# A change to a kernel

A Trainium2 kernel in raw Bass. Each change is traced through the code before it is run; then its result is given, and at the end why.

## The inputs

From the reference program:

~~~python
D_MODEL = 1024
BATCH = 1
SEQ = 1024
DEPTH = 1
HEAD_DIM = 64
D_MIX = D_MODEL
D_CONV = D_MIX // 2
D_ATTN = D_MIX - D_CONV
N_HEADS = D_ATTN // HEAD_DIM
CONV_WIDTH = 3
DILATED_BRANCHES = ((128, 1), (512, 4), (2048, 16))
BLOCK = 128
D_FF = ((-(-8 * D_MODEL // 3) + 255) // 256) * 256
D_IN = 3 * D_CONV + 3 * D_ATTN
EPS = 1e-6
N_META = 16
GRID_W = 64
Q_BLOCK = 128
A_HEADS = 8
A_HEAD_DIM = 64
A_QK_WIDTH = A_HEADS * 2 * A_HEAD_DIM
A_V_WIDTH = A_HEADS * 2 * A_HEAD_DIM
B_HEADS = 8
B_KV_HEADS = 2
B_GROUP = B_HEADS // B_KV_HEADS
B_HEAD_DIM = 128
B_Q_WIDTH = B_HEADS * B_HEAD_DIM
B_KV_WIDTH = B_KV_HEADS * B_HEAD_DIM
ROPE_THETA = 10000.0
SPLITS = (A_QK_WIDTH, A_QK_WIDTH, A_V_WIDTH, B_Q_WIDTH, B_KV_WIDTH, B_KV_WIDTH, D_MODEL, D_MODEL)
IN_WIDTH = sum(SPLITS)
N_EXPERTS = 16
EXPERT_FF = 512
CAPACITY_FACTOR = 2
_drawn_inputs = setup_inputs
def setup_inputs(seed=0):
    out = dict(first_inputs(seed))
    for name, value in second_inputs(seed + 1).items():
        if name != "x":
            out[name + "_2"] = value
    return out
def setup_inputs(seed=0):
    import zlib
    import numpy as np
    out = dict(_drawn_inputs(seed))
    spreads = {}
    factors = {'g_mix_2': 4.924,
     'lambda_q1_2': 8.0,
     'lambda_k1_2': 4.605,
     'lambda_q2_2': 4.027,
     'lambda_k2_2': 3.119,
     'g_subln_2': 8.0,
     'g_qnorm_2': 8.0,
     'g_knorm_2': 8.0,
     'g_ffn_2': 5.292}
    for name, (base, spread) in spreads.items():
        noise = np.random.default_rng([zlib.crc32(name.encode()), seed]).standard_normal(out[name].shape)
        drawn = base * np.exp(spread * noise) if base else spread * noise
        out[name] = __import__('jax').numpy.asarray(drawn.astype(out[name].dtype))
    for name, factor in factors.items():
        out[name] = (out[name] * factor).astype(out[name].dtype)
    return out
~~~

## The kernel

This version passes the check below. Parts that the changes do not touch are left out, as marked.

~~~python
from contextlib import ExitStack
import concourse.bass as bass
import numpy as np
from concourse import mybir
F32 = mybir.dt.float32
F32R = mybir.dt.float32r
U32 = mybir.dt.uint32
ALU = mybir.AluOpType
ACT = mybir.ActivationFunctionType
AX = mybir.AxisListType.X
P = 128
D = 1024
KD = D // P
T1 = 1024
META = 16
T2 = T1 + META
CH = 348
TP = 3 * CH
NT = T1 // P
BANK = 512
# ... lines 21 to 23 left out
HD = 64
# ... lines 25 to 35 left out
HB = 128
NE = 16
# ... lines 38 to 45 left out
CREDIT = 1
# ... lines 47 to 52 left out
def host_constants():
# ... lines 54 to 57 left out
    for half in (0, 64):
# ... lines 59 to 67 left out
    half = HB // 2
# ... lines 69 to 78 left out
def build(nc, A, out):
    ctx = ExitStack()
    with ctx:
# ... lines 82 to 86 left out
        def put(name, shape, dt=F32):
            t = at(name, shape, base[0], dt)
            base[0] += -(-size(shape) // 32) * 32
            return t
        class Overlay:
            def __init__(self, start, end):
                self.at, self.end = start, end
            def put(self, name, shape, dt=F32):
                t = at(name, shape, self.at, dt)
                self.at += -(-size(shape) // 32) * 32
                assert self.at <= self.end, (name, self.at, self.end)
                return t
        def sem(name):
            return ctx.enter_context(nc.semaphore(name))
# ... lines 101 to 111 left out
        small = put("small_sb", [P, 64])
# ... lines 113 to 119 left out
        norm0 = base[0]
# ... lines 121 to 124 left out
        xT_at = base[0]
# ... lines 126 to 131 left out
        o = Overlay(scratch, yT_at)
        x_in = o.put("x_in", [P, NT, D])
        meta_in = o.put("meta_in", [META, D])
        o = Overlay(xT_at, yT_at)
# ... lines 136 to 150 left out
        hid = at("hid", [P, NF, T1], xT_at)
        assert xT_at + 4 * NF * T1 <= yT_at
        hid_hi = [at(f"hid_hi{j}", [P, T1], uT_at + j * 8192, F32R) for j in range(4)]
        hid_lo = [at(f"hid_lo{j}", [P, T1], uT_at + j * 8192 + 4096, F32R) for j in range(4)]
        silu1 = sq
        x2T = at("x2T", [P, KD, TP], yT_at)
        oaT = at("oaT", [P, HEADS, TP], xT_at)
        o = Overlay(scratch, top)
        o_tok = o.put("o_tok", [P, NT + 1, D])
        biasH = o.put("biasH", [P, 2 * T1 - P])
# ... lines 161 to 172 stand in the diff
        q_grp = o.put("q_grp", [P, GROUP, T2])
        swapped = o.put("swapped", [P, T2])
        cos = o.put("cos_sb", [P, T2])
        sin = o.put("sin_sb", [P, T2])
        kTb = o.put("kTb", [P, T2])
        Vb = o.put("Vb", [P, NT + 1, HB])
        qs = o.put("qs", [P, T2])
        EB = [o.put(f"EB{j}", [P, T2]) for j in range(2)]
        PTb = [o.put(f"PTb{j}", [P, NT + 1, P]) for j in range(2)]
        o = Overlay(ob_end, top)
        mergedT = o.put("mergedT", [P, KD, TP])
        h_row = [at(f"h_row{j}", [P, D], ring0 + j * 4096) for j in range(2)]
        u_row = [at(f"u_row{j}", [P, D], ring0 + 8192 + j * 4096) for j in range(2)]
        o = Overlay(scratch, top)
# ... lines 187 to 195 left out
        router = o.put("router_sb", [P, KD, NE])
        aff = o.put("aff", [P, NT + 1, NE])
        affT = o.put("affT", [NE, T2])
        best = o.put("best", [NE, 8 * ROUNDS])
        where = o.put("where", [NE, 8 * ROUNDS], U32)
        where_f = o.put("where_f", [NE, 8 * ROUNDS])
        pick = [o.put("pick_a", [P, NE], U32), o.put("pick_b", [REST, NE], U32)]
        pick_g = [o.put("pick_g_a", [P, 1], U32), o.put("pick_g_b", [REST, 1], U32)]
        pick_s = [o.put("pick_s_a", [P, 1], U32), o.put("pick_s_b", [REST, 1], U32)]
        weight = [o.put("weight_a", [P, NE]), o.put("weight_b", [REST, NE])]
        fin = [at(f"fin{j}", [P, D], xT_at + j * 4096) for j in range(NT)]
# ... lines 207 to 209 left out
        PS = ctx.enter_context(nc.psum_tensor("PS", [P, 8, BANK], F32))
        def bank(b, n=BANK, start=0, rows=P):
            return PS[0:rows, b, start:start + n]
        def banks(b, n, width):
            return PS[:, b:b + n, 0:width]
        def wide(b, n, rows=P):
            return PS[0:rows, :, :].rearrange("p b n -> p (b n)")[:, b * BANK:b * BANK + n]
        def thirds(t):
            return t.rearrange("p (n w) -> p n w", w=CH)
        x_keep = nc.dram_tensor("x_keep", (P, KD, TP), F32, kind="Internal").ap()
        h_rows = nc.dram_tensor("h_rows", (T2, D), F32, kind="Internal").ap()
        u_rows = nc.dram_tensor("u_rows", (T2, D), F32, kind="Internal").ap()
        def cols(w, tile):
            return w[bass.ds(tile, 1)].rearrange("a p c n -> p (a c) n")
        lasting = """seen eye_ld const_ld gain_ld lam_ld eps_set pad_set gain_set lam_dot lam_exp lam_done dist_ld keep_st keep_ld as_init""".split()
        first_block = """meta_ld bias_ld x_t x_act x_dve w_ld0 w_ld1 w_rounded w_split w_used n_hi n_lo
# ... lines 226 to 235 stand in the diff
        first_sems = {n: nc.alloc_semaphore(name=n) for n in first_block}
        S.update(first_sems)
        ring_ld = [sem(f"ring_ld{j}") for j in range(6)]
        xin_lds = [sem(f"xin_ld{j}") for j in range(NT)]
        N = {s: sem(f"norm_{s}") for s in ("sq", "acc", "ss", "sd", "r", "h")}
        def load(sp, j, src):
            sp.dma_start(ring[j][:, :, :], src).then_inc(ring_ld[j], 16)
        def norm_root(act, k, width, src, n_banks, w):
# ... lines 244 to 248 left out
            act.activation(sd[:, 0:width].rearrange("p (n w) -> p n w", w=w), banks(0, n_banks, w), ACT.Sqrt,
                           scale=1.0 / D, bias=eps[:, :]).then_inc(N["sd"], 1)
        def norm_total(dve, k, width):
            for c in range(KD):
# ... lines 253 to 255 left out
                else:
                    dve.wait_ge(N["acc"], k * KD + c)
                    dve.tensor_tensor(acc[:, 0:width], acc[:, 0:width], sq[c % 2][:, 0:width], ALU.add).then_inc(N["acc"], 1)
            dve.wait_ge(N["sd"], k + 1)
            dve.reciprocal(rs[:, 0:width], sd[:, 0:width]).then_inc(N["r"], 1)
            dve.wait_ge(N["r"], k + 1)
        def normed(dve, k, dst, src, c, width):
            return dve.scalar_tensor_tensor(dst, src[:, c, 0:width], gains[:, NORM_GAINS[k] + c:NORM_GAINS[k] + c + 1], rs[:, 0:width],
                                            ALU.mult, ALU.mult)
# ... lines 265 to 268 left out
        def norm_split(dve, k, src):
            norm_total(dve, k, T1)
            for c in range(KD + 1):
# ... lines 272 to 275 left out
                if c:
                    dve.wait_ge(S["n_hi"], k * KD + c)
                    dve.tensor_tensor(u_lo[:, c - 1, :], tmp[(c - 1) % 2][:, :], u_hi[:, c - 1, :], ALU.subtract).then_inc(S["n_lo"], 1)
        def norm_round(act, k):
            for c in range(KD):
                act.wait_ge(N["h"], k * KD + c + 1)
                act.activation(u_hi[:, c, :], tmp[c % 2][:, :], ACT.Copy).then_inc(S["n_hi"], 1)
        def seen(engine):
            engine.sem_inc(S["seen"], 1)
        mm = nc.tensor.matmul
# ... lines 286 to 329 left out
        with nc.Block() as block:
# ... lines 331 to 370 left out
            def _(act):
# ... lines 372 to 388 left out
                with act.Fori(0, DCT) as p:
# ... lines 390 to 406 left out
                    def exp(u):
                        nk = (u // 2 + 1) * P
                        act.wait_ge(S["a1_max"], 2 * NS * p + 2 * last_chunk[u // 2] + u % 2 + 1)
                        if u >= 4:
                            act.wait_ge(S["a1_rd"], 16 * p + u - 3)
                        act.activation(E1[u % 4][:, 0:nk], E1[u % 4][:, 0:nk], ACT.Exp, scale=-1.0, bias=small[:, u % 4:u % 4 + 1],
                                       accum_out=small[:, 4 + u % 4:5 + u % 4]).then_inc(S["a1_e"], 1)
# ... lines 414 to 473 left out
            def _(dve):
# ... lines 475 to 493 left out
                with dve.Fori(0, DCT) as p:
                    k0 = p * 3 + 1
# ... lines 496 to 521 left out
                    def scores(s):
                        t, kc = chunks[s]
                        k0, k1 = kc * BANK, min((kc + 1) * BANK, (t + 1) * P)
                        for a in range(2):
                            u = 2 * t + a
                            part, low = small[:, 20 + u % 4:21 + u % 4], small[:, u % 4:u % 4 + 1]
# ... lines 528 to 536 left out
                    def result(u):
                        dve.wait_ge(S["a1_e"], 16 * p + u + 1)
                        dve.reciprocal(small[:, 16 + u % 4:17 + u % 4], small[:, 4 + u % 4:5 + u % 4]).then_inc(S["a1_rd"], 1)
                        dve.wait_ge(S["a1_rd"], 16 * p + u + 1)
                        dve.wait_ge(S["a1_o"], NU * p + last_turn[u] + 1)
                        dve.tensor_scalar(y_tok[:, u // 2, bass.ds(p * P + (u % 2) * HD, HD)], bank(7, HD), small[:, 16 + u % 4:17 + u % 4],
                                          None, ALU.mult).then_inc(S["a1_y"], 1)
# ... lines 544 to 628 left out
            def _(pe):
# ... lines 630 to 649 left out
                with pe.Fori(0, DCT) as p:
# ... lines 651 to 672 left out
                    def scores(s):
                        t, kc = chunks[s]
                        k0, k1 = kc * BANK, min((kc + 1) * BANK, (t + 1) * P)
# ... lines 676 to 776 left out
        with nc.Block() as block:
            @block.sync
            def _(sp):
# ... lines 780 to 835 left out
                for t in range(NT + 1):
                    rows = P if t < NT else META
                    r0 = META + t * P if t < NT else 0
                    sp.wait_ge(S["hr_c"], 2 * (t + 1))
                    sp.dma_start(h_rows[r0:r0 + rows, :], h_row[t % 2][0:rows, :]).then_inc(row_st[t % 2], 16)
                    sp.wait_ge(S["ur_c"], 2 * (t + 1))
# ... lines 842 to 851 left out
                sp.wait_ge(S["ur_t"], 2 * (NT + 1))
                sp.dma_start(g_fin[:, :], A["g_final_2"].rearrange("(a n) -> a n", a=1).broadcast_to([P, D])).then_inc(S["gfin_ld"], 16)
                sp.wait_ge(S["ex_add_a"], 16 * NE)
                sp.wait_ge(S["ex_add_b"], 16 * NE)
# ... lines 856 to 862 left out
            def _(pool):
                pool.wait_ge(S["dist_ld"], 16)
                with pool.Fori(0, HEADS) as h:
                    pool.wait_ge(S["aa_max"], h * (2 * NT + 2) + CREDIT)
                    seen(pool)
                    pool.tensor_scalar(biasH[:, :], biasH[:, :], 0.5, None, ALU.mult).then_inc(S["aa_bias"], 1)
                for g in range(KV):
                    with pool.Fori(0, GROUP) as j:
# ... lines 871 to 873 left out
                        pool.tensor_copy(qs[:, :], q_grp[:, bass.ds(j, 1), :].rearrange("p a n -> p (a n)")).then_inc(S["bb_qs"], 1)
# ... lines 875 to 878 left out
                def gather(e):
                    for r in range(2):
                        pool.tensor_copy(pick_g[r][:, :], pick[r][:, bass.ds(e, 1)]).then_inc(S["ex_pick_g"], 1)
                    pool.wait_ge(S["ex_pick_g"], e * 2 + 2)
                    seen(pool)
                    for r, done in enumerate(("ex_xa", "ex_xb")):
                        pool.indirect_dma_start(xs[r][:, :], None, u_rows, bass.IndirectOffsetOnAxis(ap=pick_g[r][:, :], axis=0)).then_inc(S[done], 16)
                def scatter(e):
                    for r in range(2):
                        pool.tensor_copy(pick_s[r][:, :], pick[r][:, bass.ds(e, 1)]).then_inc(S["ex_pick_s"], 1)
                    pool.wait_ge(S["ex_pick_s"], e * 2 + 2)
                    for r, (rows, done) in enumerate((("ex_ra", "ex_add_a"), ("ex_rb", "ex_add_b"))):
                        pool.wait_ge(S[rows], e * 2 + 2 + CREDIT)
                        seen(pool)
                        pool.indirect_dma_start(h_rows, bass.IndirectOffsetOnAxis(ap=pick_s[r][:, :], axis=0), y_row[r][:, :], None,
                                                compute_op=ALU.add).then_inc(S[done], 16)
# ... lines 895 to 898 left out
                with pool.Fori(0, NE - 1) as e:
                    pool.wait_ge(S["ex_xt"], e * 3 + 3)
                    gather(e + 1)
                    scatter(e)
                scatter(NE - 1)
            @block.scalar
            def _(act):
                act.wait_ge(S["as_init"], 1)
                act.wait_ge(S["keep_st"], 48)
# ... lines 908 to 913 stand in the diff
                    act.wait_ge(S["aa_v"], 3 * h + 3)
                    act.activation(Va[0:META, NT, :], bank(0, P, 0, META), ACT.Copy).then_inc(S["aa_vs"], 1)
                    def take_pt(t):
                        m = P if t < NT else META
                        act.wait_ge(S["aa_t"], 9 * h + t + 1)
                        if t >= 2:
                            act.wait_ge(S["aa_o"], 9 * h + t - 1)
                        act.activation(PTa[t % 2][:, 0:NT, 0:m], wide(5, NT * P).rearrange("p (j n) -> p j n", n=P)[:, :, 0:m], ACT.Copy).then_inc(S["aa_pt"], 1)
                        act.activation(PTa[t % 2][0:META, NT, 0:m], bank(7, m, 256, META), ACT.Copy).then_inc(S["aa_pt9"], 1)
                    def square(t):
                        m = P if t < NT else META
                        act.wait_ge(S["aa_y"], 9 * h + t + 1 + CREDIT)
# ... lines 926 to 944 stand in the diff
                for t in range(NT + 1):
                    m = P if t < NT else META
                    act.wait_ge(S["as_t"], 2 * t + 1)
                    act.activation(oaT[:, 0:4, t * P:t * P + m], bank(4 * (t % 2)).rearrange("p (c n) -> p c n", n=P)[:, :, 0:m], ACT.Copy,
                                   scale=g_heads[:, G_SUBI:G_SUBI + 1]).then_inc(S["as_o"], 1)
                    act.wait_ge(S["as_t"], 2 * t + 2)
                    act.activation(oaT[:, 4:8, t * P:t * P + m], bank(4 * (t % 2) + 1).rearrange("p (c n) -> p c n", n=P)[:, :, 0:m], ACT.Copy,
                                   scale=g_heads[:, G_SUBI:G_SUBI + 1]).then_inc(S["as_o"], 1)
                for g in range(KV):
                    v0, z0 = 3 * g, g * (GROUP + 1)
                    for n in range(2):
                        act.wait_ge(S["ob_v"], v0 + n + 1)
                        act.activation(Vb[:, 4 * n:4 * n + 4, :], bank(6 + n).rearrange("p (t n) -> p t n", n=P), ACT.Copy).then_inc(S["ob_vs"], 1)
                    act.wait_ge(S["ob_v"], v0 + 3)
                    act.activation(Vb[0:META, NT, :], bank(5, P, 0, META), ACT.Copy).then_inc(S["ob_vs"], 1)
                    def raw(n):
# ... lines 961 to 967 left out
                        act.activation(thirds(acc[:, :]), banks(3 * (n % 2), 3, CH), ACT.Copy, scale=gain).then_inc(S["ob_raw"], 1)
                        act.activation(thirds(sq[0][:, :]), banks(3 * (n % 2), 3, CH), ACT.Square).then_inc(S["ob_sq"], 1)
                    def root(n):
# ... lines 971 to 974 left out
                        act.activation(sd[:, 0:T1], wide(6, T1), ACT.Sqrt, scale=1.0 / HB, bias=eps[:, :]).then_inc(S["ob_sd"], 1)
                        act.activation(sd[:, T1:T2], bank(3 * (n % 2) + 2, META, 384), ACT.Sqrt, scale=1.0 / HB, bias=eps[:, :]).then_inc(S["ob_sd"], 1)
# ... lines 977 to 979 left out
                    with act.Fori(0, GROUP) as j:
                        def head(j):
                            return (g * GROUP + j) * 9
                        def take_pt(t):
# ... lines 984 to 987 left out
                            act.activation(PTb[t % 2][:, 0:NT, 0:m], wide(5, NT * P).rearrange("p (j n) -> p j n", n=P)[:, :, 0:m], ACT.Copy).then_inc(S["bb_pt"], 1)
                            act.activation(PTb[t % 2][0:META, NT, 0:m], bank(7, m, 256, META), ACT.Copy).then_inc(S["bb_pt9"], 1)
                        for t in range(NT + 1):
                            m = P if t < NT else META
                            act.wait_ge(S["bb_max"], head(j) + t + 1)
                            act.activation(EB[t % 2][0:m, :], EB[t % 2][0:m, :], ACT.Exp, scale=-1.0, bias=small[0:m, 24 + t % 2:25 + t % 2],
                                           accum_out=small[0:m, 26 + t % 2:27 + t % 2]).then_inc(S["bb_e"], 1)
                            if t >= 1:
                                take_pt(t - 1)
                        take_pt(NT)
                with act.Fori(0, KD) as d:
                    for k, (z, done, used) in enumerate((("mg_ga", "mg_sa", "mg_ma"), ("mg_gb", "mg_sb", "mg_mb"))):
                        act.wait_ge(S[z], d + 1)
                        act.wait_ge(S[used], d + CREDIT)
# ... lines 1002 to 1008 stand in the diff
                    for buf, first, src, done, st in ((h_row, 6, "hr_t", "hr_c", 0), (u_row, 2, "ur_t", "ur_c", 2)):
                        if t >= 2:
                            act.wait_ge(row_st[st + t % 2], 16 * (t // 2))
                        for n in range(2):
                            act.wait_ge(S[src], 2 * t + n + 1)
                            act.activation(buf[t % 2][0:rows, n * BANK:(n + 1) * BANK], bank(first + n, BANK, 0, rows), ACT.Copy).then_inc(S[done], 1)
                act.sem_inc(S["ex_rb"], CREDIT)
                with act.Fori(0, NE) as e:
# ... lines 1017 to 1021 left out
                    for n in range(2):
                        act.wait_ge(S["ex_r"], e * 2 + n + 1)
                        seen(act)
                        act.activation(y_row[1][:, n * BANK:(n + 1) * BANK], bank(5 + n, BANK, 0, REST), ACT.Copy,
                                       scale=weight[1][:, bass.ds(e, 1)]).then_inc(S["ex_rb"], 1)
                for t in range(NT):
                    act.wait_ge(xin_lds[t], 32)
                    act.activation(fin_sq[:, :], fin[t][:, :], ACT.Square, accum_out=fin_s[:, 0, t:t + 1]).then_inc(S["fin_q"], 1)
                    act.wait_ge(S["fin_q"], t + 1)
                    act.activation(fin_s[:, 1, t:t + 1], fin_s[:, 0, t:t + 1], ACT.Sqrt, scale=1.0 / D, bias=eps[:, :]).then_inc(S["fin_sd"], 1)
            @block.vector
            def _(dve):
                for n in ("aa_max", "aa_y", "mg_ma", "mg_mb", "ex_ra"):
                    dve.sem_inc(S[n], CREDIT)
                for n in ("ex_h", "w2_x"):
                    dve.sem_inc(S[n], 2 * CREDIT)
                dve.wait_ge(S["keep_st"], 48)
# ... lines 1039 to 1061 stand in the diff
                            dve.tensor_tensor_reduce(e[0:m, T1:T2], bank(4, META, META * k, m), zero[0:m, :].broadcast_to([m, META]), -1.0, part,
                                                     ALU.add, ALU.min, low).then_inc(S["aa_max"], 1)
                    def combine(t):
# ... lines 1065 to 1070 stand in the diff
                        dve.wait_ge(S["aa_sm"], 27 * h + 3 * t + 2)
# ... lines 1072 to 1088 stand in the diff
                for t in range(NT + 1):
                    m = P if t < NT else META
                    o3 = o_tok[0:m, t, :].rearrange("p (h n) -> p h n", n=P)
                    dve.tensor_tensor(o3, o3, ss2[0:m, t, :].unsqueeze(2).broadcast_to([m, HEADS, P]), ALU.mult).then_inc(S["as_n"], 1)
                dve.wait_ge(S["rope_ld"], 32)
                for g in range(KV):
                    z0 = g * (GROUP + 1)
                    for n in range(GROUP + 1):
# ... lines 1097 to 1103 left out
                        dve.tensor_tensor(sq[1][:, 0:T2], acc[:, 0:T2], cos[:, :], ALU.mult).then_inc(S["ob_m"], 1)
                        dve.wait_ge(S["ob_sd"], 2 * i + 2)
                        dve.reciprocal(rs[:, 0:T2], sd[:, 0:T2]).then_inc(S["ob_r"], 1)
                        dve.wait_ge(S["ob_sw"], i + 1)
                        for k in range(3):
                            w = min(CH, T2 - k * CH)
                            c = slice(k * CH, k * CH + w)
                            if i and k == 0:
                                dve.wait_ge(S["ob_m3"], i)
                            ins = dve.tensor_tensor(swapped[:, c], bank(3 * (n % 2) + k, w), sin[:, c], ALU.mult)
# ... lines 1114 to 1116 left out
                        dve.tensor_tensor(swapped[:, :], swapped[:, :], sq[1][:, 0:T2], ALU.add).then_inc(S["ob_m3"], 1)
                        dve.wait_ge(S["ob_m3"], i + 1)
                        dve.wait_ge(S["ob_r"], i + 1)
                        dve.tensor_tensor(dst, swapped[:, :], rs[:, 0:T2], ALU.mult).then_inc(S["ob_q"], 1)
                    with dve.Fori(0, GROUP) as j:
                        def head(j):
                            return (g * GROUP + j) * 9
                        def scores(t):
                            m = P if t < NT else META
                            e = EB[t % 2]
                            part, low = small[0:m, 28 + t % 2:29 + t % 2], small[0:m, 24 + t % 2:25 + t % 2]
# ... lines 1128 to 1131 left out
                            dve.tensor_tensor_reduce(e[0:m, 0:T1], wide(2 * (t % 2), T1, m), zero[0:m, :].broadcast_to([m, T1]), -1.0, BIG, ALU.add, ALU.min,
                                                     part).then_inc(S["bb_part"], 1)
                            dve.wait_ge(S["bb_part"], head(j) + t + 1)
                            seen(dve)
                            dve.tensor_tensor_reduce(e[0:m, T1:T2], bank(4, META, META * (t % 2), m), zero[0:m, :].broadcast_to([m, META]), -1.0, part,
                                                     ALU.add, ALU.min, low).then_inc(S["bb_max"], 1)
                        def divide(t):
# ... lines 1139 to 1141 left out
                            dve.reciprocal(r, small[0:m, 26 + t % 2:27 + t % 2]).then_inc(S["bb_rd"], 1)
                            dve.wait_ge(S["bb_rd"], head(j) + t + 1)
                            dve.tensor_scalar(EB[t % 2][0:m, :], EB[t % 2][0:m, :], r, None, ALU.mult).then_inc(S["bb_p"], 1)
                        def result(t):
                            m = P if t < NT else META
                            dve.wait_ge(S["bb_o"], head(j) + t + 1)
                            dve.tensor_copy(obT[:, bass.ds(g * GROUP + j, 1), t * P:t * P + m].rearrange("p a n -> p (a n)"), bank(7, m)).then_inc(S["bb_ob"], 1)
                        for t in range(NT + 1):
                            scores(t)
                            if t >= 2:
                                result(t - 2)
                            divide(t)
                        result(NT - 1)
                        result(NT)
                dve.memset(oaT[:, :, T2:TP], 0.0).then_inc(S["pad_set"], 1)
                dve.memset(obT[:, :, T2:TP], 0.0).then_inc(S["pad_set"], 1)
                with dve.Fori(0, KD) as d:
                    m = mergedT[:, bass.ds(d, 1), :].rearrange("p a (n w) -> p (a n) w", w=CH)
                    dve.wait_ge(S["mg_sa"], d + 1)
                    dve.wait_ge(S["mg_ya"], d + 1)
                    dve.tensor_tensor(m, thirds(sq[0][:, :]), banks(3, 3, CH), ALU.mult).then_inc(S["mg_ma"], 1)
                    dve.wait_ge(S["mg_sb"], d + 1)
                    dve.wait_ge(S["mg_yb"], d + 1)
                    dve.tensor_tensor(thirds(acc[:, :]), thirds(sq[1][:, :]), banks(3, 3, CH), ALU.mult).then_inc(S["mg_mb"], 1)
                    dve.wait_ge(S["mg_mb"], d + 1 + CREDIT)
                    dve.wait_ge(S["mg_ma"], d + 1 + CREDIT)
                    dve.tensor_tensor(m, m, thirds(acc[:, :]), ALU.add).then_inc(S["mg_tmp"], 1)
                dve.wait_ge(S["keep_ld"], 48)
                with dve.Fori(0, KD // 2) as i:
                    for j in range(2):
                        dve.wait_ge(S["w2_z"], 2 * i + j + 1)
# ... lines 1173 to 1200 stand in the diff
                    dve.wait_ge(S["tk_max"], r + 1)
                    dve.max_index(where[:, e8], best[:, e8], affT[:, :]).then_inc(S["tk_idx"], 1)
                    if r < ROUNDS - 1:
                        dve.wait_ge(S["tk_idx"], r + 1)
                        dve.match_replace(affT[:, :], best[:, e8], affT[:, :], -1.0).then_inc(S["tk_rep"], 1)
                        dve.wait_ge(S["tk_rep"], r + 1)
                dve.wait_ge(S["tk_idx"], ROUNDS)
                dve.tensor_copy(where_f[:, :], where[:, :]).then_inc(S["tk_f"], 1)
                dve.wait_ge(S["tk_t"], 1)
                for r, rows in enumerate((P, REST)):
                    dve.tensor_copy(pick[r][:, :], bank(0, NE, 2 * r * NE, rows)).then_inc(S["tk_c"], 1)
                    dve.tensor_copy(weight[r][:, :], bank(0, NE, (2 * r + 1) * NE, rows)).then_inc(S["tk_c"], 1)
                dve.wait_ge(S["tk_c"], 4)
                with dve.Fori(0, NE) as e:
# ... lines 1215 to 1217 left out
                    for j in range(EK):
                        dve.wait_ge(S["ex_s"], e * EK + j + 1)
                        dve.wait_ge(S["ex_u"], e * EK + j + 1)
                        dve.tensor_tensor(hidT[:, j, :], silu_e[j % 2][:, :], bank(4 + 2 * (j % 2), CAP), ALU.mult).then_inc(S["ex_h"], 1)
# ... lines 1222 to 1225 left out
                    for n in range(2):
                        dve.wait_ge(S["ex_r"], e * 2 + n + 1)
                        dve.tensor_scalar(y_row[0][:, n * BANK:(n + 1) * BANK], bank(3 + n), weight[0][:, bass.ds(e, 1)], None, ALU.mult).then_inc(S["ex_ra"], 1)
                dve.wait_ge(S["gfin_ld"], 16)
                for t in range(NT):
                    dve.wait_ge(S["fin_sd"], t + 1)
                    dve.reciprocal(fin_s[:, 2, t:t + 1], fin_s[:, 1, t:t + 1]).then_inc(S["fin_r"], 1)
                    dve.wait_ge(S["fin_r"], t + 1)
                    dve.scalar_tensor_tensor(fin[t][:, :], fin[t][:, :], fin_s[:, 2, t:t + 1], g_fin[:, :], ALU.mult, ALU.mult).then_inc(S["fin_o"], 1)
            @block.tensor
            def _(pe):
# ... lines 1237 to 1239 left out
                with pe.Fori(0, HEADS) as h:
                    pe.wait_ge(ring_ld[0], 16 * h + 16 * before[0] + 16)
                    project(ring[0], uT, 0, 3, CH).then_inc(S["aa_q"], 1)
                    pe.wait_ge(ring_ld[1], 16 * h + 16 * before[1] + 16)
                    project(ring[1], uT, 3, 3, CH).then_inc(S["aa_k"], 1)
                    pe.wait_ge(ring_ld[2], 16 * h + 16 * before[2] + 16)
                    for n in range(3):
                        if n == 1:
# ... lines 1248 to 1253 stand in the diff
                                last = mm(bank(6 + n if n < 2 else 0, P, (t % 4) * P, m), uT[:, c, t * P:t * P + m], ring[2][:, c, :],
                                          start=(c == 0), stop=(c == KD - 1))
                        last.then_inc(S["aa_v"], 1)
# ... lines 1257 to 1274 stand in the diff
                        pe.wait_ge(S["aa_c"], 9 * h + t + 1)
                        if m < P:
                            seen(pe)
                        for j in range(NT):
                            turn(bank(5 + j // 4, m, (j % 4) * P), e[0:m, j * P:(j + 1) * P], m)
                        if t >= 1:
                            pe.wait_ge(S["aa_y"], 9 * h + t + CREDIT)
                            if m < P:
                                seen(pe)
                        turn(bank(7, m, 256, META), e[0:m, T1:T2], m).then_inc(S["aa_t"], 1)
                    def values(t):
                        m = P if t < NT else META
                        pe.wait_ge(S["aa_pt"], 9 * h + t + 1)
                        pe.wait_ge(S["aa_pt9"], 9 * h + t + 1)
                        for j in range(NT):
                            mm(bank(7, P, 0, m), PTa[t % 2][:, j, 0:m], Va[:, j, :], start=(j == 0), stop=False)
                        mm(bank(7, P, 0, m), PTa[t % 2][0:META, NT, 0:m], Va[0:META, NT, :], start=False, stop=True).then_inc(S["aa_o"], 1)
# ... lines 1292 to 1299 left out
                for t in range(NT + 1):
                    m = P if t < NT else META
                    pe.wait_ge(S["as_n"], t + 1)
                    for half in range(2):
                        if t >= 2:
                            pe.wait_ge(S["as_o"], 2 * (t - 2) + half + 1)
# ... lines 1306 to 1310 left out
                for g in range(KV):
# ... lines 1312 to 1322 left out
                    def normed(n):
# ... lines 1324 to 1332 left out
                        mm(bank(first + 2, META, 384), ones[:, :], sq[0][:, T1:T2], start=True, stop=True).then_inc(S["ob_ss"], 1)
# ... lines 1334 to 1338 left out
                    for n in range(GROUP + 1):
# ... lines 1340 to 1348 left out
                        project(ring[5 if n else 4], uT, 3 * (n % 2), 3, CH).then_inc(S["ob_z"], 1)
# ... lines 1350 to 1352 left out
                    with pe.Fori(0, GROUP) as j:
                        def head(j):
                            return (g * GROUP + j) * 9
                        def scores(t):
# ... lines 1357 to 1366 left out
                            mm(bank(4, META, META * (t % 2), m), qs[:, t * P:t * P + m], kTb[:, T1:T2], start=True, stop=True).then_inc(S["bb_s"], 1)
                        def turn_probs(t):
# ... lines 1369 to 1378 left out
                            turn(bank(7, m, 256, META), EB[t % 2][0:m, T1:T2], m).then_inc(S["bb_t"], 1)
                        def values(t):
# ... lines 1381 to 1385 left out
                            mm(bank(7, m), Vb[0:META, NT, :], PTb[t % 2][0:META, NT, 0:m], start=False, stop=True).then_inc(S["bb_o"], 1)
# ... lines 1387 to 1397 left out
                with pe.Fori(0, KD) as d:
                    for k, (src, z, first, free) in enumerate(((uT, "mg_ga", 0, None), (oaT, "mg_ya", 3, "mg_mb"), (uT, "mg_gb", 0, "mg_sa"), (obT, "mg_yb", 3, "mg_ma"))):
# ... lines 1400 to 1408 left out
                        project(ring[k], src, first, 3, CH).then_inc(S[z], 1)
                before = [KV, KV * GROUP]
                pe.wait_ge(S["mg_tmp"], KD)
                with pe.Fori(0, KD // 2) as i:
                    for j in range(2):
                        pe.wait_ge(ring_ld[4 + j], 16 * i + 16 * before[j] + 16)
                        pe.wait_ge(S["w2_x"], 2 * i + j - 1 + 2 * CREDIT)
                        project(ring[4 + j], mergedT, 3 * j, 3, CH).then_inc(S["w2_z"], 1)
                norm_sum(pe, 3, 3, CH)
                pe.wait_ge(S["router_ld"], 16)
                pe.wait_ge(N["h"], 4 * KD)
                for t in range(NT + 1):
                    m = P if t < NT else META
                    for c in range(KD):
                        last = mm(bank(0, NE, t * NE, m), uT[:, c, t * P:t * P + m], router[:, c, :], start=(c == 0), stop=(c == KD - 1))
                last.then_inc(S["lg_z"], 1)
                def rows(t):
                    m = P if t < NT else META
                    for src, first, done, free in ((xT, 6, "hr_t", "hr_c"), (uT, 2, "ur_t", "ur_c")):
                        for n in range(2):
                            if t:
                                pe.wait_ge(S[free], 2 * (t - 1) + n + 1)
                            for c in range(4):
                                last = turn(bank(first + n, P, c * P, m), src[:, 4 * n + c, t * P:t * P + m])
# ... lines 1433 to 1439 stand in the diff
                    if t in (3, 7, 8):
                        last.then_inc(S["lg_t"], 1)
                for t in range(3, NT + 1):
                    rows(t)
                pe.wait_ge(S["tk_f"], 1)
                for r, (c, n) in enumerate(((0, P), (P, REST))):
                    for k, src in enumerate((where_f, best)):
                        last = turn(bank(0, NE, (2 * r + k) * NE, n), src[:, c:c + n], NE)
                last.then_inc(S["tk_t"], 1)
                pe.wait_ge(S["tk_c"], 4)
                pe.wait_ge(S["ur_c"], 2 * (NT + 1))
                pe.wait_ge(S["hr_c"], 2 * (NT + 1))
                with pe.Fori(0, NE) as e:
# ... lines 1453 to 1523 left out
~~~

## The check

Each version is built for the chip and then run in the instruction-level simulator with its race detector on. The run must end, and the outputs must be finite and agree with the reference within bounds. A version can fail by a data race, a semaphore race, a deadlock, NaN or inf, wrong values, a read of memory that it has not written, or a refusal by the build. The simulator fills memory that was never written with NaN and refuses most reads of bytes that still belong to an earlier tile. The race detector takes semaphore waits and drains, with what follows from them, as order. Queue order serves between TensorE's matmuls and transposes, except in the row-tile case below; on another engine it does not order a compute instruction's write after an earlier compute instruction's read, whatever the distance. It also counts as data races, when nothing orders them, two engines on one PSUM bank and 32-partition quadrant, reads included; two matmuls from different row tiles of one tiling mode into one bank and quadrant; and two Pool instructions in which different Q7 cores both read or both write the same 16 partitions, the cores being counted from each operand's start partition. A wait on an engine's compute instruction covers its earlier compute instructions. Most reads of SBUF or PSUM bytes last written under another tensor's name are refused, padding included.

## Change 1, to the kernel above

~~~diff
--- before.py
+++ after.py
@@ -161,12 +161,16 @@
         kmeta = o.put("kmeta", [P, 2 * META])
         qTa = o.put("qTa", [P, TP])
         kTa = o.put("kTa", [P, TP])
+        q_parts = [o.put(f"q_parts{k}", [P, TP], F32R) for k in range(2)]
         Va = o.put("Va", [P, NT + 1, P])
         EA = [[o.put(f"EA{j}{m}", [P, T2]) for m in range(2)] for j in range(2)]
         PTa = [o.put(f"PTa{j}", [P, NT + 1, P]) for j in range(2)]
         ss2 = at("ss2", [P, NT + 1, HEADS], norm0)
         junk = at("junk", [P, P], norm0 + 512)
         rs2 = at("rs2", [P, NT + 1, HEADS], norm0 + 1024 + 512)
+        o = Overlay(norm0 + 2048, xT_at)
+        k_lead = [o.put(f"k_lead{k}", [P, TP], F32R) for k in range(2)]
+        k_rest = [o.put(f"k_rest{k}", [P, TP], F32R) for k in range(2)]
         o = Overlay(scratch, top)
         obT = o.put("obT", [P, HEADS, TP])
         ob_end = o.at
@@ -226,10 +230,10 @@
             conv_u conv_a conv_k conv_y mix_sq mix_acc cn_sum cn_sd cn_r cn_n cn_hi cn_lo
             a1_sq a1_ss a1_sd a1_r a1_qn a1_vf a1_vt a1_vs a1_s a1_max a1_e a1_t a1_pt_d a1_pt_a a1_o a1_y a1_rd
             a1_ysq a1_ysd a1_yr a1_yn a1_yt a1_hi a1_lo wo_x up_s up_h hid_hi hid_lo dn_z dn_x""".split()
-        second_block = """aa_bias aa_q aa_k aa_v aa_qs aa_ks aa_vs aa_s aa_part aa_max aa_e aa_sm aa_c aa_t aa_pt aa_pt9 aa_o aa_y aa_ssq as_sd
+        second_block = """aa_bias aa_q aa_k aa_v aa_qs aa_qh aa_ql aa_kh aa_ks aa_vs aa_s aa_part aa_max aa_e aa_sm aa_c aa_t aa_pt aa_pt9 aa_o aa_y aa_ssq as_sd
             as_r as_n as_t as_o ob_v ob_vs ob_z ob_raw ob_sq ob_ss ob_sd ob_r ob_sw ob_m ob_m2 ob_m3 ob_q rope_ld bb_qs bb_s bb_part
             bb_max bb_e bb_rd bb_p bb_t bb_pt bb_pt9 bb_o bb_ob mg_ga mg_ya mg_gb mg_yb mg_sa mg_sb mg_ma mg_mb mg_tmp w2_z w2_x
-            router_ld lg_z lg_set lg_c lg_max lg_sub lg_e lg_sum lg_r lg_aff lg_t lg_tc hr_t hr_c ur_t ur_c tk_max tk_idx
+            router_ld lg_z router_step    lg_e    lg_t  hr_t hr_c ur_t ur_c tk_max tk_idx
             tk_rep tk_f tk_t tk_c ex_pick_g ex_pick_s ex_xa ex_xb ex_xt ex_xc ex_g ex_u ex_s ex_h ex_y ex_yt ex_r ex_ra ex_rb
             ex_add_a ex_add_b ex_free gfin_ld fin_q fin_sd fin_r fin_o fin_st""".split()
         S = {n: sem(n) for n in lasting}
@@ -908,6 +912,14 @@
                 with act.Fori(0, HEADS) as h:
                     act.wait_ge(S["aa_q"], h + 1)
                     act.activation(thirds(qTa[:, :]), banks(0, 3, CH), ACT.Copy, scale=HD ** -0.5).then_inc(S["aa_qs"], 1)
+                    act.wait_ge(S["aa_qs"], h + 1)
+                    for k in range(2):
+                        half = slice(k * HD, (k + 1) * HD)
+                        act.activation(q_parts[k][half, :], qTa[half, :], ACT.Copy).then_inc(S["aa_qh"], 1)
+                    act.wait_ge(S["aa_ks"], 7 * h + 1)
+                    for k in range(2):
+                        for n in (k, 1 - k):
+                            act.activation(k_lead[k][n * HD:(n + 1) * HD, :], kTa[k * HD:(k + 1) * HD, :], ACT.Copy).then_inc(S["aa_kh"], 1)
                     for n in range(2):
                         act.wait_ge(S["aa_v"], 3 * h + n + 1)
                         act.activation(Va[:, 4 * n:4 * n + 4, :], bank(6 + n).rearrange("p (t n) -> p t n", n=P), ACT.Copy).then_inc(S["aa_vs"], 1)
@@ -926,19 +938,31 @@
                         act.activation(junk[0:m, :], o_tok[0:m, t, bass.ds(h * P, P)], ACT.Square,
                                        accum_out=ss2[0:m, t, bass.ds(h, 1)]).then_inc(S["aa_ssq"], 1)
                         act.wait_ge(S["aa_ssq"], 9 * h + t + 1)
+                    def exp(t, k):
+                        m = P if t < NT else META
+                        act.wait_ge(S["aa_max"], 18 * h + 2 * t + k + 1 + CREDIT)
+                        e = EA[t % 2][k]
+                        act.activation(e[0:m, :], e[0:m, :], ACT.Exp, scale=-1.0, bias=small[0:m, 8 + 2 * (t % 2) + k:9 + 2 * (t % 2) + k],
+                                       accum_out=small[0:m, 12 + 2 * (t % 2) + k:13 + 2 * (t % 2) + k]).then_inc(S["aa_e"], 1)
+                    def result(t):
+                        m = P if t < NT else META
+                        act.wait_ge(S["aa_o"], 9 * h + t + 1)
+                        seen(act)
+                        act.activation(o_tok[0:m, t, bass.ds(h * P, P)], bank(7, P, 0, m), ACT.Copy, scale=small[0:m, 20 + t % 3:21 + t % 3]).then_inc(S["aa_y"], 1)
                     for t in range(NT + 1):
-                        m = P if t < NT else META
-                        for k in range(2):
-                            act.wait_ge(S["aa_max"], 18 * h + 2 * t + k + 1 + CREDIT)
-                            e = EA[t % 2][k]
-                            act.activation(e[0:m, :], e[0:m, :], ACT.Exp, scale=-1.0, bias=small[0:m, 8 + 2 * (t % 2) + k:9 + 2 * (t % 2) + k],
-                                           accum_out=small[0:m, 12 + 2 * (t % 2) + k:13 + 2 * (t % 2) + k]).then_inc(S["aa_e"], 1)
+                        exp(t, 0)
+                        if t >= 2:
+                            result(t - 2)
+                        exp(t, 1)
                         if t >= 1:
                             take_pt(t - 1)
                         if t >= 3:
                             square(t - 3)
+                    result(NT - 1)
                     take_pt(NT)
-                    for t in range(NT - 2, NT + 1):
+                    square(NT - 2)
+                    result(NT)
+                    for t in range(NT - 1, NT + 1):
                         square(t)
                 act.wait_ge(S["aa_ssq"], 9 * HEADS)
                 act.activation(rs2[:, :, :], ss2[:, :, :], ACT.Sqrt, scale=1.0 / P, bias=eps[:, :]).then_inc(S["as_sd"], 1)
@@ -1002,7 +1026,7 @@
                         act.activation(thirds(sq[k][:, :]), banks(0, 3, CH), ACT.Sigmoid).then_inc(S[done], 1)
                 act.wait_ge(S["w2_x"], KD + 2 * CREDIT)
                 norm_root(act, 3, TP, xT, 3, CH)
-                act.wait_ge(S["lg_sub"], 1)
+                act.wait_ge(S["router_step"], 5)
                 act.activation(aff[:, :, :], aff[:, :, :], ACT.Exp).then_inc(S["lg_e"], 1)
                 for t in range(NT + 1):
                     rows = P if t < NT else META
@@ -1039,23 +1063,34 @@
                 dve.memset(kmeta[:, :], 0.0).then_inc(S["as_init"], 1)
                 dve.wait_ge(S["as_init"], 2)
                 with dve.Fori(0, HEADS) as h:
+                    for k in range(2):
+                        half, other = slice(k * HD, (k + 1) * HD), slice((1 - k) * HD, (2 - k) * HD)
+                        dve.wait_ge(S["aa_qh"], 2 * h + k + 1)
+                        dve.tensor_tensor(q_parts[k][other, :], qTa[half, :], q_parts[k][half, :], ALU.subtract).then_inc(S["aa_ql"], 1)
                     dve.wait_ge(S["aa_k"], h + 1)
                     dve.tensor_copy(thirds(kTa[:, :]), banks(3, 3, CH)).then_inc(S["aa_ks"], 1)
+                    dve.wait_ge(S["aa_ks"], 7 * h + 1)
                     for k in range(2):
                         half = slice(k * HD, (k + 1) * HD)
-                        dve.tensor_copy(kmeta[half, k * META:(k + 1) * META], PS[half, 5, T1 - 2 * CH:T2 - 2 * CH]).then_inc(S["aa_ks"], 1)
+                        dve.tensor_copy(kmeta[half, k * META:(k + 1) * META], kTa[half, T1:T2]).then_inc(S["aa_ks"], 1)
+                    for k in range(2):
+                        for n in range(2):
+                            half = slice(k * HD, (k + 1) * HD)
+                            if n == 0:
+                                dve.wait_ge(S["aa_kh"], 4 * h + 2 * k + 1)
+                            dve.tensor_tensor(k_rest[k][n * HD:(n + 1) * HD, :], kTa[half, :], k_lead[k][half, :], ALU.subtract).then_inc(S["aa_ks"], 1)
                     dve.wait_ge(S["aa_bias"], h + 1)
                     def scores(t):
                         m = P if t < NT else META
-                        dve.wait_ge(S["aa_s"], 9 * h + t + 1)
-                        if t >= 2:
-                            dve.wait_ge(S["aa_t"], 9 * h + t - 1)
-                        seen(dve)
                         for k in range(2):
                             e = EA[t % 2][k]
                             low = small[0:m, 8 + 2 * (t % 2) + k:9 + 2 * (t % 2) + k]
                             part = small[0:m, 16 + k:17 + k]
                             bias = biasH[:, T1 - P - t * P:2 * T1 - P - t * P] if t < NT else zero[0:m, :].broadcast_to([m, T1])
+                            dve.wait_ge(S["aa_s"], 18 * h + 2 * t + k + 1)
+                            if t >= 2 and k == 0:
+                                dve.wait_ge(S["aa_t"], 9 * h + t - 1)
+                            seen(dve)
                             dve.tensor_tensor_reduce(e[0:m, 0:T1], wide(2 * k, T1, m), bias, -1.0, BIG, ALU.add, ALU.min, part).then_inc(S["aa_part"], 1)
                             dve.wait_ge(S["aa_part"], 18 * h + 2 * t + k + 1)
                             seen(dve)
@@ -1065,6 +1100,8 @@
                         m = P if t < NT else META
                         den = [small[0:m, 12 + 2 * (t % 2) + k:13 + 2 * (t % 2) + k] for k in range(2)]
                         r2, c2, r1 = small[0:m, 40 + t % 2:41 + t % 2], small[0:m, 42 + t % 2:43 + t % 2], small[0:m, 20 + t % 3:21 + t % 3]
+                        if t >= 3:
+                            dve.wait_ge(S["aa_y"], 9 * h + t - 2 + CREDIT)
                         dve.wait_ge(S["aa_e"], 18 * h + 2 * t + 2)
                         dve.reciprocal(r2, den[1]).then_inc(S["aa_sm"], 1)
                         dve.reciprocal(r1, den[0]).then_inc(S["aa_sm"], 1)
@@ -1072,17 +1109,9 @@
                         dve.tensor_scalar(c2, den[0], r2, lam_sm[0:m, 4:5], ALU.mult, ALU.mult).then_inc(S["aa_sm"], 1)
                         dve.wait_ge(S["aa_sm"], 27 * h + 3 * t + 3)
                         dve.scalar_tensor_tensor(EA[t % 2][0][0:m, :], EA[t % 2][1][0:m, :], c2, EA[t % 2][0][0:m, :], ALU.mult, ALU.add).then_inc(S["aa_c"], 1)
-                    def result(t):
-                        m = P if t < NT else META
-                        dve.wait_ge(S["aa_o"], 9 * h + t + 1)
-                        dve.tensor_scalar(o_tok[0:m, t, bass.ds(h * P, P)], bank(7, P, 0, m), small[0:m, 20 + t % 3:21 + t % 3], None, ALU.mult).then_inc(S["aa_y"], 1)
                     for t in range(NT + 1):
                         scores(t)
-                        if t >= 2:
-                            result(t - 2)
                         combine(t)
-                    result(NT - 1)
-                    result(NT)
                 dve.wait_ge(S["as_sd"], 1)
                 dve.reciprocal(ss2[:, :, :], rs2[:, :, :]).then_inc(S["as_r"], 1)
                 dve.wait_ge(S["as_r"], 1)
@@ -1173,28 +1202,28 @@
                         residual(dve, 2 * i + j, 3 * j, 3, CH, "w2_x", None)
                 dve.wait_ge(S["w2_x"], KD + 2 * CREDIT)
                 norm_apply(dve, 3, TP, xT, uT)
-                dve.memset(aff[:, :, :], 0.0).then_inc(S["lg_set"], 1)
-                dve.wait_ge(S["lg_set"], 1)
+                dve.memset(aff[:, :, :], 0.0).then_inc(S["router_step"], 1)
+                dve.wait_ge(S["router_step"], 1)
                 dve.wait_ge(S["lg_z"], 1)
-                dve.tensor_copy(aff[:, 0:NT, :], bank(0, NT * NE).rearrange("p (t n) -> p t n", n=NE)).then_inc(S["lg_c"], 1)
-                dve.tensor_copy(aff[0:META, NT, :], bank(0, NE, NT * NE, META)).then_inc(S["lg_c"], 1)
-                dve.wait_ge(S["lg_c"], 2)
+                dve.tensor_copy(aff[:, 0:NT, :], bank(0, NT * NE).rearrange("p (t n) -> p t n", n=NE)).then_inc(S["router_step"], 1)
+                dve.tensor_copy(aff[0:META, NT, :], bank(0, NE, NT * NE, META)).then_inc(S["router_step"], 1)
+                dve.wait_ge(S["router_step"], 3)
                 row_max, row_sum = small[:, 32:32 + NT + 1], small[:, 48:48 + NT + 1]
-                dve.tensor_reduce(row_max, aff[:, :, :], AX, ALU.max).then_inc(S["lg_max"], 1)
-                dve.wait_ge(S["lg_max"], 1)
-                dve.tensor_tensor(aff[:, :, :], aff[:, :, :], row_max.unsqueeze(2).broadcast_to([P, NT + 1, NE]), ALU.subtract).then_inc(S["lg_sub"], 1)
+                dve.tensor_reduce(row_max, aff[:, :, :], AX, ALU.max).then_inc(S["router_step"], 1)
+                dve.wait_ge(S["router_step"], 4)
+                dve.tensor_tensor(aff[:, :, :], aff[:, :, :], row_max.unsqueeze(2).broadcast_to([P, NT + 1, NE]), ALU.subtract).then_inc(S["router_step"], 1)
                 dve.wait_ge(S["lg_e"], 1)
-                dve.tensor_reduce(row_sum, aff[:, :, :], AX, ALU.add).then_inc(S["lg_sum"], 1)
-                dve.wait_ge(S["lg_sum"], 1)
-                dve.reciprocal(row_max, row_sum).then_inc(S["lg_r"], 1)
-                dve.wait_ge(S["lg_r"], 1)
-                dve.tensor_tensor(aff[:, :, :], aff[:, :, :], row_max.unsqueeze(2).broadcast_to([P, NT + 1, NE]), ALU.mult).then_inc(S["lg_aff"], 1)
+                dve.tensor_reduce(row_sum, aff[:, :, :], AX, ALU.add).then_inc(S["router_step"], 1)
+                dve.wait_ge(S["router_step"], 6)
+                dve.reciprocal(row_max, row_sum).then_inc(S["router_step"], 1)
+                dve.wait_ge(S["router_step"], 7)
+                dve.tensor_tensor(aff[:, :, :], aff[:, :, :], row_max.unsqueeze(2).broadcast_to([P, NT + 1, NE]), ALU.mult).then_inc(S["router_step"], 1)
                 for n in range(2):
                     dve.wait_ge(S["lg_t"], n + 1)
-                    dve.tensor_copy(affT[:, META + n * BANK:META + (n + 1) * BANK], bank(n, BANK, 0, NE)).then_inc(S["lg_tc"], 1)
+                    dve.tensor_copy(affT[:, META + n * BANK:META + (n + 1) * BANK], bank(n, BANK, 0, NE)).then_inc(S["router_step"], 1)
                 dve.wait_ge(S["lg_t"], 3)
-                dve.tensor_copy(affT[:, 0:META], bank(4, META, 0, NE)).then_inc(S["lg_tc"], 1)
-                dve.wait_ge(S["lg_tc"], 3)
+                dve.tensor_copy(affT[:, 0:META], bank(4, META, 0, NE)).then_inc(S["router_step"], 1)
+                dve.wait_ge(S["router_step"], 11)
                 for r in range(ROUNDS):
                     e8 = slice(8 * r, 8 * r + 8)
                     dve.max(best[:, e8], affT[:, :]).then_inc(S["tk_max"], 1)
@@ -1248,6 +1277,7 @@
                             pe.wait_ge(S["aa_y"], 9 * h + CREDIT)
                         if n == 2:
                             pe.wait_ge(S["aa_qs"], h + 1)
+                            pe.wait_ge(S["aa_ql"], 2 * h + 2)
                         for t in range(4 * n, min(4 * n + 4, NT + 1)):
                             m = P if t < NT else META
                             for c in range(KD):
@@ -1257,18 +1287,22 @@
                     def scores(t):
                         m = P if t < NT else META
                         if t == 0:
-                            pe.wait_ge(S["aa_ks"], 3 * h + 3)
+                            pe.wait_ge(S["aa_ks"], 7 * h + 7)
                             pe.wait_ge(S["aa_vs"], 3 * h + 3)
-                        else:
-                            pe.wait_ge(S["aa_max"], 18 * h + 2 * t + CREDIT)
-                        if m < P:
-                            seen(pe)
-                        for k0 in (0, BANK):
-                            for a in range(2):
-                                r = slice(a * HD, (a + 1) * HD)
-                                mm(bank(2 * a + k0 // BANK, BANK, 0, m), qTa[r, t * P:t * P + m], kTa[r, k0:k0 + BANK], start=True, stop=True)
-                        last = mm(bank(4, 2 * META, 0, m), qTa[:, t * P:t * P + m], kmeta[:, :], start=True, stop=True)
-                        last.then_inc(S["aa_s"], 1)
+                        for k in range(2):
+                            if t:
+                                pe.wait_ge(S["aa_part"], 18 * h + 2 * t + k - 1)
+                            for keys, part in ((0, k_lead), (1, k_rest)):
+                                for b in range(2):
+                                    last = mm(bank(2 * k + b, BANK, 0, m), q_parts[k][:, t * P:t * P + m], part[k][:, b * BANK:(b + 1) * BANK],
+                                              start=(keys == 0), stop=(keys == 1))
+                            if k == 0:
+                                if t:
+                                    pe.wait_ge(S["aa_max"], 18 * h + 2 * t + CREDIT)
+                                if m < P:
+                                    seen(pe)
+                                last = mm(bank(4, 2 * META, 0, m), qTa[:, t * P:t * P + m], kmeta[:, :], start=True, stop=True)
+                            last.then_inc(S["aa_s"], 1)
                     def turn_probs(t):
                         m = P if t < NT else META
                         e = EA[t % 2][0]
@@ -1433,7 +1467,7 @@
                             last.then_inc(S[done], 1)
                 for t in range(3):
                     rows(t)
-                pe.wait_ge(S["lg_aff"], 1)
+                pe.wait_ge(S["router_step"], 8)
                 for t in range(NT + 1):
                     m = P if t < NT else META
                     last = turn(bank(t // 4 if t < NT else 4, m, (t % 4) * P, NE), aff[0:m, t, :], m)
~~~

### Trace

1. The diff, hunk by hunk.
 - Buffers: `q_parts` (two [128,1044] F32R) goes into the scratch overlay. `k_lead` and `k_rest` go at `norm0 + 2048` up to `xT_at`.
 - Semaphores: adds aa_qh, aa_ql, aa_kh and router_step; drops lg_set, lg_c, lg_max, lg_sub, lg_sum, lg_r, lg_aff, lg_tc.
 - ACT: rounds q and k into the parts; takes over `result` (bank 7, aa_y); reorders its loop; the router Exp waits router_step 5.
 - DVE: computes the remainders; `kmeta` now comes from `kTa`; aa_ks is 7 per head; aa_s is 2 per t; new aa_y wait in `combine`; loses `result`; router chain renamed.
 - PE: waits aa_ql; `scores` uses 128-row F32R matmuls into banks 0-3, aa_part and aa_max gates; waits router_step 8.

2. Space. Does scratch still fit under `top`? The A overlay holds o_tok 36864, biasH 7680, kmeta 128, qTa and kTa 8384, q_parts 8384, Va 4608, EA 16640, PTa 9216, in all 91904 bytes. The B overlay starts at the same `scratch` with obT 33408, q_grp 16640, five T2 rows 20800, Vb 4608, EB 8320, PTb 9216, in all 92992 under the same `top`. A stays smaller. The second overlay needs 2048 + 4·4192 = 18816 bytes before `xT_at`. Its bound is in left-out lines; sq twice, acc, sd and rs at TP width would give 20960. rs2 ends at 1536 + 288 = 1824, below 2048.

3. Foreign bytes: k_lead and k_rest lie on norm buffers. Could a later reader see their bytes? In B, `acc` and `sq[0]` are written through `thirds` over all of TP, `sd` over T2, `rs` and `sq[1]` over T2, before reads of the same ranges. The merge writes all of sq and acc, and norm 3 runs at TP width. WAR: ACT's first write there follows ob_z, after every PE score on that queue. Closed on the printed lines.

4. Algebra. For k=0, `q_parts[0]` holds q_hi in rows 0-63 and q_lo in 64-127. `k_lead[0]` holds k_hi of the head in both halves, `k_rest[0]` k_lo in both. The two matmuls sum (q_hi+q_lo)·k_hi + (q_hi+q_lo)·k_lo, the full product. For k=1 the halves swap and the sum is the same. start falls on the first part, stop on the second; groups for b=0 and 1 sit in different banks, so neither clears the other's bits. All 1044 columns and 128 rows are written before reading.

5. Operands. `tensor_tensor(q_parts[k][other], qTa[half], q_parts[k][half])` has both SBUF inputs starting in one quadrant; k_rest likewise. This satisfies the Trainium skill's VectorE page, which warns about inputs in different quadrants. Only the output moves between partitions 0 and 64. Full-height matmuls also remove the two row tiles.

6. q counts. ACT gives aa_qh 2h+1, 2h+2; DVE waits 2h+k+1, where the needed half is written. PE waits aa_ql 2h+2 before scores, which implies both aa_qh. Overwrite next head: ACT waits aa_q h+1, behind PE's last scores. DVE's read of qTa is behind aa_max waits ACT has already made.

7. k counts. Per head aa_ks is 1+2+4 = 7; ACT and DVE wait 7h+1, PE 7h+7. aa_kh is 4 per head. For k=0, 4h+1 means rows 0-63 of k_lead[0]; for k=1 the order (1,0) makes 4h+3 mean rows 64-127 of k_lead[1]. Does PE see the fourth copy? It waits aa_vs 3h+3, issued later on ACT, which covers it. DVE overwrites kTa next head after aa_qh, which covers ACT's copies. kmeta reads kTa after 7h+1.

8. Score banks. t=0: aa_ks 7h+7 covers DVE's old reads, and aa_vs frees bank 0. t=1: k=0 waits aa_part 18h+1 (banks 0,1 read), then aa_max 18h+3 before bank 4, both bank-4 reads of t=0; k=1 waits aa_part 18h+2. t=8: 18h+15, 18h+17, 18h+16. DVE waits aa_s 18h+2t+k+1: 1,2 at t=0, 17,18 at t=8. Bank 4 is done before the first increment. Is `part` (column 16+k) overwritten too early by DVE's next trip? aa_s for k=0 follows PE's aa_max wait, so that earlier read is ordered.

9. ACT loop, deadlock question. Lines 1292-1299 hold PE's order and are left out. What the old DVE required was result(t-1) after scores(t+1), with `turn_probs(t)` waiting aa_y for result(t-1); the old order therefore had scores(t+1) before turn_probs(t). The new ACT places result(t-1) after exp(t+1,0), needing only DVE scores(t+1). result(t-2) needs values(t-2), which needs take_pt(t-2), done in trip t-1. take_pt(t-1) needs aa_t(t-1), which needs result(t-2), just issued. Tail: result(7) needs take_pt(7), done at t=8; then take_pt(8), square(6), result(8), squares 7, 8. No cycle appears.

10. `r1` at column 20+t%3 is now read by ACT. DVE rewrites it at t=3 after aa_y 9h+1+CREDIT, which is result(0); at t=8 after 9h+6+CREDIT, result(5). For t<3 of the next head, aa_qh covers results 6-8. ACT sees r1 through aa_o, PE, aa_c. Bank 7: turn waits aa_y, v projection waits aa_y 9h+CREDIT, values waits aa_pt9.

11. aa_y now has two incrementing engines: DVE's CREDIT and ACT's results. Can both meet a wait? PE at head 0 waits aa_y 1 before v n=1; ACT's first increment needs aa_o from PE later, so only the credit meets it. Every later value counts the ordered credit plus in-order ACT increments. Waits by DVE and ACT at 2 or more follow the same chain. Closed.

12. Router chain: memset 1, copies 2 and 3, max 4, subtract 5, sum 6, reciprocal 7, multiply 8, three affT copies 9-11. Waits are 1, 3, 4, 5 (ACT), 6, 7, 8 (PE), 11. One engine increments, and lg_e and lg_t hold it back from running past 5 and 8. No printed line uses a dropped name.

13. Weighing: the riskiest accesses are the PE reads of all four k_lead halves, closed by `pe.wait_ge(S["aa_vs"], 3 * h + 3)`, and the mixed aa_y, closed by the chain through aa_o. Residual risk lies in the unprinted norm extent and PE loop order. The forecast is a pass.

Verdict before the run: it passes the check (chance of passing: 85 in 100).

### Result

The version passed the check.

## Why change 1 passed

A near version failed with a data race:

~~~text
PsumBankConflict: PSUM bank conflict (core 0): DVE READ(PS) and the earlier Activation READ(PS) both use PSUM bank 0, partitions 0-31, and nothing orders them: the earlier instruction is Activation instruction #298 and engine DVE is only synchronized with Activation instructions through #296.
Prior Instruction I-4047 : ACT Activation out=[dt.float32@qTa_116_set:[[1044, 128], [1, 1044]]] in=[dt.float32@PS_set:[[4096, 128], [512, 3], [1, 348]], 0, 0.125, 0] func=ActivationFunctionType.Copy  update:S[aa_qs]++1
[cut]
~~~

From that version to this one (the hunks that bear on the fault; 2 others are left out):

~~~diff
--- before.py
+++ after.py
@@ -911,12 +912,13 @@
                 with act.Fori(0, HEADS) as h:
                     act.wait_ge(S["aa_q"], h + 1)
+                    act.activation(thirds(qTa[:, :]), banks(0, 3, CH), ACT.Copy, scale=HD ** -0.5).then_inc(S["aa_qs"], 1)
+                    act.wait_ge(S["aa_qs"], h + 1)
                     for k in range(2):
                         half = slice(k * HD, (k + 1) * HD)
-                        act.activation(thirds(q_parts[k][half, :]), PS[half, 0:3, 0:CH], ACT.Copy, scale=HD ** -0.5).then_inc(S["aa_qh"], 1)
-                    act.activation(thirds(qTa[:, :]), banks(0, 3, CH), ACT.Copy, scale=HD ** -0.5).then_inc(S["aa_qs"], 1)
-                    act.wait_ge(S["aa_k"], h + 1)
+                        act.activation(q_parts[k][half, :], qTa[half, :], ACT.Copy).then_inc(S["aa_qh"], 1)
+                    act.wait_ge(S["aa_ks"], 7 * h + 1)
                     for k in range(2):
-                        for n in range(2):
-                            act.activation(thirds(k_lead[k][n * HD:(n + 1) * HD, :]), PS[k * HD:(k + 1) * HD, 3:6, 0:CH], ACT.Copy).then_inc(S["aa_kh"], 1)
+                        for n in (k, 1 - k):
+                            act.activation(k_lead[k][n * HD:(n + 1) * HD, :], kTa[k * HD:(k + 1) * HD, :], ACT.Copy).then_inc(S["aa_kh"], 1)
                     for n in range(2):
                         act.wait_ge(S["aa_v"], 3 * h + n + 1)
@@ -1065,15 +1067,17 @@
                         half, other = slice(k * HD, (k + 1) * HD), slice((1 - k) * HD, (2 - k) * HD)
                         dve.wait_ge(S["aa_qh"], 2 * h + k + 1)
-                        dve.scalar_tensor_tensor(thirds(q_parts[k][other, :]), PS[half, 0:3, 0:CH], HD ** -0.5, thirds(q_parts[k][half, :]),
-                                                 ALU.mult, ALU.subtract).then_inc(S["aa_ql"], 1)
+                        dve.tensor_tensor(q_parts[k][other, :], qTa[half, :], q_parts[k][half, :], ALU.subtract).then_inc(S["aa_ql"], 1)
                     dve.wait_ge(S["aa_k"], h + 1)
+                    dve.tensor_copy(thirds(kTa[:, :]), banks(3, 3, CH)).then_inc(S["aa_ks"], 1)
+                    dve.wait_ge(S["aa_ks"], 7 * h + 1)
+                    for k in range(2):
+                        half = slice(k * HD, (k + 1) * HD)
+                        dve.tensor_copy(kmeta[half, k * META:(k + 1) * META], kTa[half, T1:T2]).then_inc(S["aa_ks"], 1)
                     for k in range(2):
                         for n in range(2):
                             half = slice(k * HD, (k + 1) * HD)
-                            dve.wait_ge(S["aa_kh"], 4 * h + 2 * k + n + 1)
-                            dve.tensor_tensor(thirds(k_rest[k][n * HD:(n + 1) * HD, :]), PS[half, 3:6, 0:CH], thirds(k_lead[k][half, :]), ALU.subtract).then_inc(S["aa_ks"], 1)
-                    for k in range(2):
-                        half = slice(k * HD, (k + 1) * HD)
-                        dve.tensor_copy(kmeta[half, k * META:(k + 1) * META], PS[half, 5, T1 - 2 * CH:T2 - 2 * CH]).then_inc(S["aa_ks"], 1)
+                            if n == 0:
+                                dve.wait_ge(S["aa_kh"], 4 * h + 2 * k + 1)
+                            dve.tensor_tensor(k_rest[k][n * HD:(n + 1) * HD, :], kTa[half, :], k_lead[k][half, :], ALU.subtract).then_inc(S["aa_ks"], 1)
                     dve.wait_ge(S["aa_bias"], h + 1)
                     def scores(t):
~~~

The easiest place to break is the step after the q and k projections, where ACT and DVE both need the same products. The deciding rule, in the message and on the Trainium skill's PSUM page alike, is that two engines may not touch one bank and 32-partition quadrant unordered, reads included.

Here each projected bank has one reader. For q, only ACT reads banks 0 to 2, through `act.activation(thirds(qTa[:, :]), banks(0, 3, CH), ...)`; the rounding copies and DVE's subtract then use `qTa` in SBUF. For k, only DVE reads banks 3 to 5, through `dve.tensor_copy(thirds(kTa[:, :]), banks(3, 3, CH))`; ACT's `k_lead` copies and `kmeta` use `kTa`.

In the near version ACT issued two `q_parts` copies and then the `qTa` copy, all from banks 0 to 2. DVE's `scalar_tensor_tensor` read `PS[half, 0:3, 0:CH]` after only `2 * h + k + 1` counts of aa_qh. For k = 0 that covers the first copy, likely #296, and not the `qTa` copy #298 that the message names. The DVE side is cut from the message; partitions 0-31 fit k = 0. The near `k_lead` and `k_rest` lines share banks 3 to 5 in the same way; the message shown does not report them.

On a chip. No chip run of this version is shown, and a pass in the simulator leaves that open.

The trace in hindsight. The forecast was right. 

Steps 6 to 8 came nearest to deciding it: they checked aa_qh, aa_ks, aa_kh and the score-bank gates, and those counts hold. None of them says that after the projection ACT alone reads banks 0 to 2 and DVE alone banks 3 to 5; the near run turns on the first of these. The closing step names the `k_lead` reads and aa_y as riskiest instead.

Step 3's "follows ob_z", the norm extent in step 2 and the PE loop order in step 9 rest on left-out lines. The pass settles the fit of the new overlay, the absence of a deadlock and the mixed aa_y for the simulator.

To carry over. When a change splits one projected PSUM result into parts on two engines, list every reader of each bank: a wait on one engine's first copy does not order its later copies from that bank, and reads against reads count.
